# HGRN2 output gate computed token-major through the wide product path, and a reworked tail for the gated PLE block and final norm

A Trainium2 kernel in Tile, reviewed for correctness before it was run.

## The reference

~~~python
import jax, jax.numpy as jnp
from jax import lax
import numpy as np
D_MODEL = 2048
BATCH = 1
SEQ = 256
DEPTH = 1
CHUNK = 64
CONV_WIDTH = 1024
CONV_K = 3
HG_HEADS = 8
HG_DK = 128
HG_DV = 128
HG_WIDTH = HG_HEADS * HG_DK
HG_CHUNK = 16
ATT_HEADS = 8
ATT_DH = 128
ATT_WIDTH = ATT_HEADS * ATT_DH
ATT_LEFT_CHUNKS = 8
BAND = ATT_LEFT_CHUNKS + 1
MAX_REL_DIST = 256
D_FF = 4 * D_MODEL
PLE_DIM = 256
N_BRANCH = 3
EPS = 1e-6
LB_FLOOR = 1e-30
MASK_VALUE = -1e30
IN_COLS = 3 * CONV_WIDTH + 4 * HG_WIDTH + 3 * ATT_WIDTH + N_BRANCH * D_MODEL
kernel_name = "hybrid_gated_conv_hgrn2_chunkattn_encoder"
def rms_norm(x, g):
    x32 = x.astype(jnp.float32)
    y = x32 * lax.rsqrt(jnp.mean(x32 * x32, axis=-1, keepdims=True) + EPS)
    return (y * g.astype(jnp.float32)).astype(x.dtype)
def causal_depthwise_conv(u, w):
    return lax.conv_general_dilated(
        u, w[:, None, :].astype(u.dtype), window_strides=(1,),
        padding=[(CONV_K - 1, 0)], dimension_numbers=("NWC", "WIO", "NWC"),
        feature_group_count=u.shape[-1])
def hgrn2(q, f_logit, i, g, lb, norm_g):
    B, S, _ = q.shape
    n = S // HG_CHUNK
    f32 = jnp.float32
    shp = (B, n, HG_CHUNK, HG_HEADS, HG_DK)
    z = f_logit.astype(f32)
    lb = lb.astype(f32)
    log_f = jnp.logaddexp(jnp.log(jnp.maximum(lb, LB_FLOOR)),
                          jnp.log1p(-lb) + jax.nn.log_sigmoid(z))
    k = (1.0 - lb) * jax.nn.sigmoid(-z)
    qc = q.astype(f32).reshape(shp)
    kc = k.reshape(shp)
    vc = i.astype(f32).reshape(B, n, HG_CHUNK, HG_HEADS, HG_DV)
    G = jnp.cumsum(log_f.reshape(shp), axis=2)
    causal = jnp.tril(jnp.ones((HG_CHUNK, HG_CHUNK), bool))[None, None, :, :, None, None]
    diff = G[:, :, :, None] - G[:, :, None, :]
    decay = jnp.where(causal, jnp.exp(jnp.where(causal, diff, 0.0)), 0.0)
    A = jnp.einsum("bnthk,bnshk,bntshk->bnhts", qc, kc, decay)
    o_intra = jnp.einsum("bnhts,bnshv->bnthv", A, vc)
    G_last = G[:, :, -1]
    q_dec = qc * jnp.exp(G)
    k_dec = kc * jnp.exp(G_last[:, :, None] - G)
    chunk_decay = jnp.exp(G_last)
    def step(state, xs):
        qd, kd, v, dec = xs
        o = jnp.einsum("bthk,bhkv->bthv", qd, state)
        state = dec[..., None] * state + jnp.einsum("bshk,bshv->bhkv", kd, v)
        return state, o
    xs = (jnp.moveaxis(q_dec, 1, 0), jnp.moveaxis(k_dec, 1, 0),
          jnp.moveaxis(vc, 1, 0), jnp.moveaxis(chunk_decay, 1, 0))
    s0 = jnp.zeros((B, HG_HEADS, HG_DK, HG_DV), f32)
    _, o_inter = lax.scan(step, s0, xs)
    o = (o_intra + jnp.moveaxis(o_inter, 0, 1)).reshape(B, S, HG_HEADS, HG_DV)
    o = o * lax.rsqrt(jnp.mean(o * o, axis=-1, keepdims=True) + EPS) * norm_g.astype(f32)
    o = o.reshape(B, S, HG_WIDTH) * jax.nn.silu(g.astype(f32))
    return o.astype(q.dtype)
def rel_bias_index():
    a = np.arange(CHUNK)[:, None, None]
    j = np.arange(BAND)[None, :, None]
    b = np.arange(CHUNK)[None, None, :]
    rel = (BAND - 1 - j) * CHUNK + a - b
    idx = np.clip(rel, -MAX_REL_DIST, MAX_REL_DIST) + MAX_REL_DIST
    return idx.reshape(CHUNK, BAND * CHUNK)
def chunk_band_attention(q, k, v, rel_table):
    B, S, _ = q.shape
    n = S // CHUNK
    f32 = jnp.float32
    qc = q.reshape(B, n, CHUNK, ATT_HEADS, ATT_DH)
    pad = ((0, 0), (ATT_LEFT_CHUNKS, 0), (0, 0), (0, 0), (0, 0))
    kp = jnp.pad(k.reshape(B, n, CHUNK, ATT_HEADS, ATT_DH), pad)
    vp = jnp.pad(v.reshape(B, n, CHUNK, ATT_HEADS, ATT_DH), pad)
    band_idx = jnp.arange(n)[:, None] + jnp.arange(BAND)[None, :]
    kb = kp[:, band_idx].reshape(B, n, BAND * CHUNK, ATT_HEADS, ATT_DH)
    vb = vp[:, band_idx].reshape(B, n, BAND * CHUNK, ATT_HEADS, ATT_DH)
    valid = jnp.repeat(band_idx >= ATT_LEFT_CHUNKS, CHUNK, axis=1)
    bias = rel_table[:, rel_bias_index()].astype(f32)
    s = jnp.einsum("bnqhd,bnkhd->bnhqk", qc, kb).astype(f32) * (ATT_DH ** -0.5) + bias[None, None]
    s = jnp.where(valid[None, :, None, None, :], s, MASK_VALUE)
    pr = jax.nn.softmax(s, axis=-1).astype(v.dtype)
    o = jnp.einsum("bnhqk,bnkhd->bnqhd", pr, vb)
    return o.reshape(B, S, ATT_WIDTH)
def setup_inputs(seed: int = 0) -> dict:
    key = jax.random.key(seed)
    ks = jax.random.split(key, 20)
    f32 = jnp.float32
    def nrm(k, shape, scale):
        return jax.random.normal(k, shape, f32) * scale
    return {
        "x": nrm(ks[0], (BATCH, SEQ, D_MODEL), 1.0),
        "p": nrm(ks[1], (DEPTH, BATCH, SEQ, PLE_DIM), 1.0),
        "w_in": nrm(ks[2], (DEPTH, D_MODEL, IN_COLS), D_MODEL ** -0.5),
        "conv_w": nrm(ks[3], (DEPTH, CONV_K, CONV_WIDTH), CONV_K ** -0.5),
        "hg_lb_logits": nrm(ks[4], (DEPTH, HG_WIDTH), 0.5),
        "hg_norm_g": 1.0 + nrm(ks[5], (DEPTH, HG_DV), 0.02),
        "att_rel_bias": nrm(ks[6], (DEPTH, ATT_HEADS, 2 * MAX_REL_DIST + 1), 0.2),
        "w_branch": nrm(ks[7], (DEPTH, N_BRANCH, CONV_WIDTH, D_MODEL), CONV_WIDTH ** -0.5),
        "w_o": nrm(ks[8], (DEPTH, D_MODEL, D_MODEL), D_MODEL ** -0.5),
        "w_ff1": nrm(ks[9], (DEPTH, D_MODEL, D_FF), D_MODEL ** -0.5),
        "w_ff2": nrm(ks[10], (DEPTH, D_FF, D_MODEL), D_FF ** -0.5),
        "w_ple_in": nrm(ks[11], (DEPTH, PLE_DIM, D_MODEL), PLE_DIM ** -0.5),
        "w_ple_gate": nrm(ks[12], (DEPTH, D_MODEL, D_MODEL), D_MODEL ** -0.5),
        "g_mix": 1.0 + nrm(ks[13], (DEPTH, D_MODEL), 0.02),
        "g_ff": 1.0 + nrm(ks[14], (DEPTH, D_MODEL), 0.02),
        "g_ple": 1.0 + nrm(ks[15], (DEPTH, D_MODEL), 0.02),
        "g_final": 1.0 + nrm(ks[16], (D_MODEL,), 0.02),
    }
def reference(x, p, w_in, conv_w, hg_lb_logits, hg_norm_g, att_rel_bias, w_branch, w_o,
              w_ff1, w_ff2, w_ple_in, w_ple_gate, g_mix, g_ff, g_ple, g_final):
    lb_sm = jax.nn.softmax(hg_lb_logits.astype(jnp.float32), axis=0)
    lb_all = jnp.cumsum(lb_sm, axis=0) - lb_sm[0]
    split_points = [int(v) for v in np.cumsum(
        [CONV_WIDTH] * 3 + [HG_WIDTH] * 4 + [ATT_WIDTH] * 3 + [D_MODEL] * 2)]
    h = x
    for l in range(DEPTH):
        xn = rms_norm(h, g_mix[l])
        proj = xn @ w_in[l]
        (cb, cc, ch, hq, hf, hi, hg, aq, ak, av,
         gate_a, gate_b, gate_c) = jnp.split(proj, split_points, axis=-1)
        y_conv = cb * causal_depthwise_conv(cc * ch, conv_w[l])
        y_hg = hgrn2(hq, hf, hi, hg, lb_all[l], hg_norm_g[l])
        y_att = chunk_band_attention(aq, ak, av, att_rel_bias[l])
        merged = (jax.nn.sigmoid(gate_a) * (y_conv @ w_branch[l, 0])
                  + jax.nn.sigmoid(gate_b) * (y_hg @ w_branch[l, 1])
                  + jax.nn.sigmoid(gate_c) * (y_att @ w_branch[l, 2]))
        h = h + merged @ w_o[l]
        hn = rms_norm(h, g_ff[l])
        h = h + jnp.square(jax.nn.relu(hn @ w_ff1[l])) @ w_ff2[l]
        ple_gate = jax.nn.sigmoid(rms_norm(h, g_ple[l]) @ w_ple_gate[l])
        h = h + ple_gate * (p[l] @ w_ple_in[l])
    return rms_norm(h, g_final)
_drawn_inputs = setup_inputs
def setup_inputs(seed=0):
    import zlib
    import numpy as np
    out = dict(_drawn_inputs(seed))
    spreads = {}
    factors = {'hg_norm_g': 8.0, 'att_rel_bias': 4.234, 'g_ff': 3.489, 'g_ple': 8.0, 'g_final': 2.904}
    for name, (base, spread) in spreads.items():
        noise = np.random.default_rng([zlib.crc32(name.encode()), seed]).standard_normal(out[name].shape)
        drawn = base * np.exp(spread * noise) if base else spread * noise
        out[name] = __import__('jax').numpy.asarray(drawn.astype(out[name].dtype))
    for name, factor in factors.items():
        out[name] = (out[name] * factor).astype(out[name].dtype)
    return out
~~~

## The kernel before

This version passed the check below.

~~~python
from contextlib import ExitStack
import concourse.bass as bass
import concourse.tile as tile
from concourse import mybir
from concourse._compat import with_exitstack
F32 = mybir.dt.float32
F32R = mybir.dt.float32r
U32 = mybir.dt.uint32
AF = mybir.ActivationFunctionType
ALU = mybir.AluOpType
AX = mybir.AxisListType
P = 128
T = 256
D = 2048
NK = D // P
CW = 1024
DFF = 8192
PLE = 256
EPS = 1e-6
LB_FLOOR = 1e-30
MASK = -1e30
MAX_REL = 256
GH = 4
NFG = 4
FT = DFF // P // NFG
WARM = 8
NORM_AT = 5
NC = D // 512
TURN_AT = 2
HALF = D // 2
GATES = ((1, "hg"), (2, "at"), (0, "cv"))
SEVEN = (1, 2, 4, 6)
SEVEN_FF = (2, 3, 5)
C_CB, C_CC, C_CH, C_HQ, C_HF, C_HI, C_HG, C_AQ, C_AK, C_AV = [1024 * i for i in range(10)]
C_GA, C_GB, C_GC = 10240, 12288, 14336
def units():
    def tile_a(name, row, col, n):
        return [("a", name, row + 1024 * j, col) for j in range(n)]
    def tile_b(name, col, row=0, n=8):
        return [("b", name, row + 256 * j, col) for j in range(n)]
    def half_b(name, col, row=0, n=8, seven=()):
        for g in range(n):
            r = row + 256 * g
            if g in seven:
                yield "c", name, (r, col), (r, col + 512)
                yield "c", name, (r + P, col + 512), (r + P, col)
            else:
                yield "b", name, r, col
                yield "b", name, r, col + 512
    out = []
    for g in range(2):
        out += tile_b("w_in", C_HI + 512 * g)
        for h in range(4 * g, 4 * g + 4):
            for c in (C_HQ, C_HF, C_HG):
                out += tile_a("w_in", 0, c + P * h, 2)
        for h in range(4 * g, 4 * g + 4):
            for c in (C_AQ, C_AK):
                out += tile_a("w_in", 0, c + P * h, 2)
        out += tile_b("w_in", C_AV + 512 * g)
    for h in range(2):
        out += half_b("w_branch", HALF * h, GATES[0][0] * CW, 4)
    for j, _ in GATES:
        for h in range(2):
            out += half_b("w_in", (C_GA, C_GB, C_GC)[j] + HALF * h, seven=SEVEN)
            if j == GATES[0][0]:
                for i in range(4 * h, 4 * h + 4):
                    for c in (C_CC, C_CH, C_CB):
                        out += tile_a("w_in", 0, c + P * i, 2)
            else:
                out += half_b("w_branch", HALF * h, j * CW, 4)
    for c in range(NC):
        out += tile_b("w_o", 512 * c)
    for c in range(NC):
        out += tile_b("w_ple_in", 512 * c, 0, 1)
    for f in range(NFG):
        for h in range(2):
            out += half_b("w_ff1", f * 2048 + HALF * h, seven=SEVEN_FF)
        for h in range(2):
            out += half_b("w_ff2", HALF * h, f * 2048, seven=SEVEN_FF)
    for c in range(NC):
        out += tile_b("w_ple_gate", 512 * c)
    return out
@with_exitstack
def encoder_kernel(ctx: ExitStack, tc: tile.TileContext, xT, xtok, pT, wst, gains, gfin, convw, lblog,
                   normg, relb, out):
    nc = tc.nc
    V, S, G, PE = nc.vector, nc.scalar, nc.gpsimd, nc.tensor
    cst = ctx.enter_context(tc.tile_pool(name="cst", bufs=1))
    wp = ctx.enter_context(tc.tile_pool(name="wp", bufs=5))
    big = ctx.enter_context(tc.tile_pool(name="big", bufs=1))
    ev = ctx.enter_context(tc.tile_pool(name="ev", bufs=6))
    PS = bass.MemoryType.PSUM
    acc = tc.alloc_tile_pool(name="acc", bufs=4, space=PS, reuse_waits="tile")
    bgp = tc.alloc_tile_pool(name="bgp", bufs=2, space=PS, reuse_waits="tile")
    class Banks:
        def __init__(self, pool, name):
            self.pool, self.name = pool, name
        def tile(self, shape, dtype, name):
            return self.pool.tile(shape, dtype, name=self.name, tag="bank")
    def tt(out_, a, b, op):
        V.tensor_tensor(out_, a, b, op=op)
    gn = cst.tile([P, 3, NK], F32, name="gn")
    zeros = cst.tile([P, P], F32, name="zeros")
    V.memset(zeros, 0.0)
    wz = bgp.tile([P, 512], F32, name="bg")
    for _ in range(WARM):
        PE.matmul(wz[:, 0:P], zeros, zeros, start=True, stop=True)
    warm = cst.tile([P, 2], F32, name="warm")
    V.memset(warm, 1.0)
    S.activation(warm[:, 0:1], warm[:, 1:2], AF.Copy)
    g_mix, g_ff, g_ple = (gn[:, j, :] for j in range(3))
    xr = big.tile([P, NK, T], F32, name="xr", tag="b16", bufs=2)
    class Stream:
        def __init__(self):
            self.n = 0
            self.raw = None
        def whole(self):
            assert self.n % 2 == 0 and self.n >= 8
            raw = wp.tile([P, 2, 1024], F32, name="raw", bufs=3)
            nc.sync.dma_start(raw, wst[self.n // 2].rearrange("p (a b) -> p a b", a=2))
            self.n += 2
            return raw.rearrange("p a b -> p (a b)")
        def unit(self, hi=None, lo=None, adds=False):
            r, half = divmod(self.n, 2)
            if half == 0:
                self.raw = wp.tile([P, 2, 1024], F32, name="raw", bufs=3)
                if r == 0:
                    for k in range(4):
                        a, b = divmod(k, 2)
                        w = slice(512 * b, 512 * b + 512)
                        nc.sync.dma_start(self.raw[:, a, w], wst[0, :, 512 * k:512 * k + 512])
                        if k == 0:
                            nc.sync.dma_start(gn, gains)
                        load_x(k, 1)
                elif r < 4:
                    for j in range(2):
                        load_x(4 * r + 2 * j, 2)
                        nc.sync.dma_start(self.raw[:, j, :], wst[r, :, 1024 * j:1024 * j + 1024])
                else:
                    nc.sync.dma_start(self.raw, wst[r].rearrange("p (a b) -> p a b", a=2))
            self.n += 1
            raw = self.raw[:, half, :]
            if hi is None:
                hi = wp.tile([P, 1024], F32R, name="hi")
            if lo is None:
                lo = wp.tile([P, 1024], F32R, name="lo")
            if adds:
                assert r >= 4
                S.activation(lo, raw, AF.Copy, scale=-1.0)
                G.dma_start(lo, raw, accum_op=ALU.add)
                S.activation(hi, raw, AF.Copy)
                return hi, lo
            m = 2 if r < 4 else 1
            for j in range(m):
                w = slice(1024 // m * j, 1024 // m * (j + 1))
                if r < 4:
                    k = 4 * r + 2 * half + j
                    split(XN[:, k, :], xr[:, k, :], g_mix[:, k:k + 1])
                S.activation(hi[:, w], raw[:, w], AF.Copy)
                tt(lo[:, w], raw[:, w], hi[:, w].bitcast(F32), ALU.subtract)
            return hi, lo
    XN = big.tile([P, NK, 512], F32R, name="XN", tag="b32")
    def load_x(k, n):
        nc.sync.dma_start(xr[:, k:k + n, :], xT[:, k:k + n, :])
    def split(dst, src, gain=None):
        if gain is None:
            S.activation(dst[:, 0:T], src, AF.Copy)
            tt(dst[:, T:2 * T], src, dst[:, 0:T].bitcast(F32), ALU.subtract)
        else:
            S.activation(dst[:, 0:T], src, AF.Copy, scale=gain)
            V.scalar_tensor_tensor(dst[:, T:2 * T], src, gain, dst[:, 0:T].bitcast(F32),
                                   op0=ALU.mult, op1=ALU.subtract)
    def wide(name="wide"):
        return ev.tile([P, 512], F32, name=name, tag="w2")
    def narrow(name):
        return wide(name)[:, 0:T]
    stream = Stream()
    nxt = stream.unit
    def mm_a(ps, unit, x, k0, nk=8, first=False, last=False, w0=0):
        hi, lo = unit
        for j in range(nk):
            w = slice(w0 + P * j, w0 + P * j + P)
            k = k0 + j
            PE.matmul(ps, hi[:, w], x[:, k, :], start=first and j == 0, stop=False,
                      skip_group_check=True)
            PE.matmul(ps[:, 0:T], lo[:, w], x[:, k, 0:T], start=False, stop=last and j == nk - 1,
                      skip_group_check=True)
    def joined(ps):
        t = narrow("t")
        S.activation(t, ps[:, T:2 * T], AF.Copy)
        s = narrow("s")
        tt(s, ps[:, 0:T], t, ALU.add)
        return s
    def prod_a(x, n=2):
        ps = acc.tile([P, 512], F32, name="ps")
        for j in range(n):
            mm_a(ps, nxt(), x, 8 * j, first=j == 0, last=j == n - 1)
            if j < n - 1:
                step()
        return joined(ps)
    side = []
    def step():
        for it in side[:]:
            if next(it, StopIteration) is StopIteration:
                side.remove(it)
    def mm_b(ps, unit, x, k0, t, first=False, last=False):
        hi, lo = unit
        for j in range(2):
            k = k0 + j
            w = slice(512 * j, 512 * j + 512)
            xh, xl = block(x, k, t)
            PE.matmul(ps, xh, hi[:, w], start=first and j == 0, stop=False)
            PE.matmul(ps, xh, lo[:, w], start=False, stop=False)
            PE.matmul(ps, xl, hi[:, w], start=False, stop=last and j == 1)
    def prod_t(x, n=8):
        ps = [acc.tile([P, 512], F32, name="ps") for _ in range(2)]
        for u in range(n):
            unit = nxt()
            for t in range(2):
                mm_b(ps[t], unit, x, 2 * u, t, first=u == 0, last=u == n - 1)
            step()
        return ps
    def mm3(ps, x, w, first=False, last=False):
        PE.matmul(ps, x[0], w[0], start=first, stop=False)
        PE.matmul(ps, x[0], w[1], start=False, stop=False)
        PE.matmul(ps, x[1], w[0], start=False, stop=last)
    def block(x, k, t):
        if isinstance(x, list):
            x, k = x[k // 8], k % 8
        return x[:, k, P * t:P * t + P], x[:, k, T + P * t:T + P * t + P]
    def split_w(w, n):
        hi = wp.tile([P, 1024], F32R, name="hi")
        lo = wp.tile([P, 1024], F32R, name="lo")
        S.activation(hi[:, 0:n], w, AF.Copy)
        tt(lo[:, 0:n], w, hi[:, 0:n].bitcast(F32), ALU.subtract)
        return [(hi[:, a:a + 512], lo[:, a:a + 512]) for a in range(0, n, 512)]
    def seven(c, y, x, k, xs, first, last):
        raw = stream.whole()
        b11, = split_w(raw[:, 0:512], 512)
        mm3(y[0], block(x, k, 0), b11, first, last)
        t13 = twp.tile([P, 1024], F32, name="tw", bufs=2)
        tt(t13, raw[:, 512:1536], raw[:, 0:1024], ALU.subtract)
        b22, b21 = split_w(raw[:, 1024:2048], 1024)
        mm3(c[1], (xs[:, 3, :], xs[:, 7, :]), b22)
        mm3(c[0], block(x, k + 1, 0), b21)
        t24 = twp.tile([P, 1024], F32, name="tw", bufs=2)
        tt(t24[:, 0:512], raw[:, 1024:1536], t13[:, 0:512], ALU.subtract)
        tt(t24[:, 512:1024], raw[:, 1536:2048], t24[:, 0:512], ALU.subtract)
        t1, t3 = split_w(t13, 1024)
        mm3(y[1], (xs[:, 0, :], xs[:, 4, :]), t1, first, last)
        mm3(y[3], (xs[:, 2, :], xs[:, 6, :]), t3, first, last)
        t2, t4 = split_w(t24, 1024)
        mm3(y[2], (xs[:, 1, :], xs[:, 5, :]), t2, first, last)
        mm3(c[2], block(x, k + 1, 1), t4)
    def forms(xs, a):
        f = ev.tile([P, 4, P], F32, name="f", tag="w2")
        tt(f[:, 0, :], a[:, 0, P:T], a[:, 1, P:T], ALU.add)
        tt(f[:, 1, :], f[:, 0, :], a[:, 0, 0:P], ALU.subtract)
        tt(f[:, 2, :], a[:, 0, 0:P], a[:, 0, P:T], ALU.subtract)
        tt(f[:, 3, :], a[:, 1, 0:P], f[:, 1, :], ALU.subtract)
        S.activation(xs[:, 0:4, :], f, AF.Copy)
        tt(xs[:, 4:8, :], f, xs[:, 0:4, :].bitcast(F32), ALU.subtract)
    def prod_h(x, n=8, xs={}, adds=False, into=None):
        c = [acc.tile([P, 512], F32, name="ps") for _ in range(4)]
        y = o = None
        for g in range(n):
            if g in xs:
                if y is None:
                    y = [acc.tile([P, 512], F32, name="ps") for _ in range(4)]
                seven(c, y, x, 2 * g, xs[g], g == min(xs), g == max(xs))
                step()
                continue
            for h in range(2):
                unit = nxt(adds=adds and h == 0)
                for t in range(2):
                    mm_b(c[2 * t + h], unit, x, 2 * g, t, first=g == 0, last=g == n - 1)
                step()
            if xs and g > max(xs) and o is None:
                o = [wide("o") for _ in range(4)]
                S.activation(o[0], y[0], AF.Copy)
                tt(o[1], y[2], o[0], ALU.add)
                tt(o[2], y[3], o[1], ALU.add)
                tt(o[1], y[1], o[1], ALU.add)
                tt(o[3], y[1], o[2], ALU.add)
                if into:
                    for i in range(4):
                        tt(into[i], into[i], o[i], ALU.add)
                    o = into
        if not xs:
            return c
        for i in range(4):
            tt(o[i], c[i], o[i], ALU.add)
        return o
    def prod_b(x, dst):
        ps = prod_t(x)
        def evacuate():
            yield
            yield
            for t in range(2):
                S.activation(dst[:, t, :], ps[t], AF.Copy, scale=rcol[:, t:t + 1])
        side.append(evacuate())
    def turn(src, c, put, at=TURN_AT):
        for _ in range(at):
            yield
        for q in range(2):
            pt = bgp.tile([P, 2, T], F32, name="bg")
            for b in range(2):
                for t in range(2):
                    PE.transpose(pt[:, b, P * t:P * t + P],
                                 src[t][:, P * (2 * q + b):P * (2 * q + b) + P], ident)
            put(4 * c + 2 * q, pt)
    ident = cst.tile([P, P], F32, name="ident")
    ones_d = cst.tile([P, P], F32, name="ones_d")
    mask1 = cst.tile([P, 64], F32, name="mask1")
    masks = {H: cst.tile([P, 3, 32 // H], F32, name=f"mask{H}") for H in (2, 8, 32)}
    epst = cst.tile([P, 1], F32, name="epst")
    G.memset(ones_d, 1.0 / D)
    G.memset(epst, EPS)
    G.memset(ident, 1.0)
    G.affine_select(out=ident, in_=ident, compare_op=ALU.is_equal, fill=0.0, base=0,
                    pattern=[[-1, P]], channel_multiplier=1)
    def block_mask(m, step, lo, n):
        count = m.shape[1]
        G.memset(m, 1.0)
        G.affine_select(out=m, in_=m, compare_op=ALU.is_ge, fill=0.0, base=-lo,
                        pattern=[[-step, count]], channel_multiplier=1)
        G.affine_select(out=m, in_=m, compare_op=ALU.is_ge, fill=0.0, base=lo + n - 1,
                        pattern=[[step, count]], channel_multiplier=-1)
    block_mask(mask1, 2, 0, 1)
    for H, m in masks.items():
        for j in range(3):
            block_mask(m[:, j, :], 4 * H, j * H, H)
    rstd = cst.tile([P, T], F32, name="rstd")
    rcol = cst.tile([P, 2], F32, name="rcol")
    def norm1():
        for _ in range(NORM_AT):
            yield
        a = p1.tile([P, 4, T], F32, name="sq4", tag="aq")
        S.activation(a, xr[:, 0:4, :], AF.Square)
        for r in range(1, 4):
            yield
            b = p1.tile([P, 4, T], F32, name="sq4", tag=("ak", "av")[r % 2])
            S.activation(b, xr[:, 4 * r:4 * r + 4, :], AF.Square)
            tt(a, a, b, ALU.add)
        tt(a[:, 0:2], a[:, 0:2], a[:, 2:4], ALU.add)
        tt(a[:, 0], a[:, 0], a[:, 1], ALU.add)
        S.activation(rstd, mean_square(a[:, 0]), AF.Sqrt, bias=epst)
        V.reciprocal(rstd, rstd)
        yield
        pc = bgp.tile([P, 512], F32, name="bg")
        for t in range(2):
            PE.matmul(pc[:, t:t + 1], rstd[:, P * t:P * t + P], ones_d[:, 0:1], start=True, stop=True)
        S.activation(rcol, pc[:, 0:2], AF.Copy, scale=float(D // P))
    def mean_square(ss):
        pr = bgp.tile([P, 512], F32, name="bg")
        PE.matmul(pr[:, 0:T], ones_d, ss, start=True, stop=True)
        return pr[:, 0:T]
    yhg = big.tile([P, 8, 512], F32R, name="yhg", tag="b16", bufs=2)
    yat = big.tile([P, 8, 512], F32R, name="yat", tag="b16", bufs=2)
    p1 = tc.alloc_tile_pool(name="p1", bufs=1, reuse_waits="tile")
    def scaled(dst):
        tt(dst, prod_a(XN), rstd, ALU.mult)
        step()
    cw = cst.tile([P, 3, 8], F32, name="cw")
    lbl = cst.tile([P, 8], F32, name="lbl")
    ng = cst.tile([P, 1], F32, name="ng")
    lb = cst.tile([P, 8], F32, name="lb")
    le = cst.tile([P, 8], F32, name="le")
    lr = cst.tile([P, 8], F32, name="lr")
    lbf = cst.tile([P, 8], F32, name="lbf")
    oml = cst.tile([P, 8], F32, name="oml")
    def small_inputs():
        nc.sync.dma_start(cw, convw)
        nc.sync.dma_start(lbl, lblog)
        nc.sync.dma_start(ng, normg)
        tt(lb, lbl, lbl, ALU.subtract)
        S.activation(le, lb, AF.Exp)
        V.reciprocal(lr, le)
        tt(le, le, lr, ALU.mult)
        tt(lb, le, le, ALU.subtract)
        V.tensor_scalar(lbf, lb, LB_FLOOR, None, op0=ALU.max)
        V.tensor_scalar(oml, lb, -1.0, 1.0, op0=ALU.mult, op1=ALU.add)
    def hgrn(g, W, q, f, k, sg, v):
        n8 = 2 * GH
        AT = p1.tile([P, n8, P], F32, name="AT")
        X = p1.tile([P, GH, P], F32, name="X")
        G.memset(AT, 0.0)
        qa, ka, fa = (a.rearrange("p h t -> p (h t)") for a in (q, k, f))
        Wt = W.rearrange("p (h t) c -> p h t c", t=2)
        def scores(t):
            pl = bgp.tile([P, GH, T], F32, name="pl", bufs=1)
            for h in range(GH):
                PE.matmul(pl[:, h, 0:192], k[:, h, P * t:P * t + P], W[:, 2 * h + t, :],
                          start=True, stop=True)
            return pl, AT[:, GH * t:GH * t + GH, :]
        q2, k2, f2 = (a.rearrange("p (n two) -> p n two", two=2) for a in (qa, ka, fa))
        tt(q.rearrange("p h (t c) -> p h t c", t=2), Wt[:, :, :, 0:P],
           f.rearrange("p h (t c) -> p h t c", t=2), ALU.mult)
        S.activation(W[:, :, P:192], q2[:, :, 1].rearrange("p (c n) -> p c n", n=64), AF.Copy)
        yield
        yield
        id_b = ident.bitcast(U32)[:, None, :].to_broadcast([P, GH, P])
        m_b = mask1.bitcast(U32)[:, None, :].to_broadcast([P, GH, 64])
        for t in range(2):
            pl, at = scores(t)
            V.copy_predicated(at, id_b, pl[:, :, 0:P])
            V.copy_predicated(at.rearrange("p h (n two) -> p h n two", two=2)[:, :, :, 1], m_b,
                              pl[:, :, P:192])
            if t == 0:
                yield
        tt(q2[:, :, 1], q2[:, :, 1], f2[:, :, 0], ALU.mult)
        tt(k2[:, :, 0], k2[:, :, 0], f2[:, :, 1], ALU.mult)
        tot = p1.tile([P, GH * T // 2], F32, name="tot2")
        tt(tot, f2[:, :, 0], f2[:, :, 1], ALU.mult)
        for H in (2, 8, 32):
            n, nb = GH * T // (4 * H), 32 // H
            q4, k4 = (a.rearrange("p (n j i) -> p n j i", j=4, i=H) for a in (qa, ka))
            W6 = W.rearrange("p c (b j i) -> p (c b) j i", j=6, i=H)
            t4 = tot.rearrange("p (n j) -> p n j", j=4)
            def over(a, m):
                return a.to_broadcast([P, a.shape[1], m, H])
            S.activation(W6[:, :, 0:2, :], q4[:, :, 1:3, :], AF.Copy)
            S.activation(W6[:, :, 3, :], q4[:, :, 3, :], AF.Copy)
            tt(W6[:, :, 2::3, :], q4[:, :, 2:4, :], over(t4[:, :, 1:3, None], 2), ALU.mult)
            tt(W6[:, :, 4, :], W6[:, :, 5, :], t4[:, :, 1:2].to_broadcast([P, n, H]), ALU.mult)
            if H < 32:
                u = p1.tile([P, n, 2], F32, name=f"u{H}")
                nt = p1.tile([P, n], F32, name=f"tot{4 * H}")
                tt(u[:, :, 1], t4[:, :, 2], t4[:, :, 3], ALU.mult)
                tt(u[:, :, 0], t4[:, :, 1], u[:, :, 1], ALU.mult)
                tt(nt, t4[:, :, 0], u[:, :, 0], ALU.mult)
            else:
                u = p1.tile([P, n, 2], F32, name=f"u{H}")
                tt(u[:, :, 1], t4[:, :, 2], t4[:, :, 3], ALU.mult)
                tt(u[:, :, 0], t4[:, :, 1], u[:, :, 1], ALU.mult)
            yield
            yield
            mk = masks[H].bitcast(U32)
            for t in range(2):
                pl, at = scores(t)
                a4 = at.rearrange("p h (b j i) -> p h b j i", j=4, i=H)
                p6 = pl[:, :, 0:192].rearrange("p h (b j i) -> p h b j i", j=6, i=H)
                for j, (tq, sk) in enumerate(((1, 0), (2, 1), (2, 0), (3, 2), (3, 0), (3, 1))):
                    m = mk[:, sk, None, :, None].to_broadcast([P, GH, nb, H])
                    V.copy_predicated(a4[:, :, :, tq, :], m, p6[:, :, :, j, :])
                if t == 0:
                    yield
            ks = slice(0, n, 2) if H == 32 else slice(0, n)
            qs = slice(1, n, 2) if H == 32 else slice(0, n)
            tt(q4[:, qs, 1:4, :], W6[:, qs, 0:5:2, :], over(t4[:, qs, 0:1, None], 3), ALU.mult)
            tt(k4[:, ks, 2, :], k4[:, ks, 2, :],
               t4[:, ks, 3:4].to_broadcast([P, k4[:, ks].shape[1], H]), ALU.mult)
            tt(k4[:, ks, 0:2, :], k4[:, ks, 0:2, :], over(u[:, ks, :, None], 2), ALU.mult)
            if H < 32:
                tot = nt
        yield
        pl = bgp.tile([P, GH, P], F32, name="bg")
        for h in range(GH):
            PE.matmul(pl[:, h, :], k[:, h, 0:P], q[:, h, P:T], start=True, stop=True)
        S.activation(X, pl, AF.Copy)
        yield
        yield
        os = p1.tile([P, 2, GH, P], F32, name="os", tag="W")
        ms = p1.tile([P, 2, GH], F32, name="ms")
        for t in range(2):
            po = bgp.tile([P, GH, P], F32, name="bg")
            for h in range(GH):
                v0, v1 = (v[:, u, P * h:P * h + P] for u in range(2))
                if t:
                    PE.matmul(po[:, h, :], X[:, h, :], v0, start=True, stop=False)
                    PE.matmul(po[:, h, :], AT[:, GH + h, :], v1, start=False, stop=True)
                else:
                    PE.matmul(po[:, h, :], AT[:, h, :], v0, start=True, stop=True)
            for h in range(GH):
                S.activation(os[:, t, h, :], po[:, h, :], AF.Square, accum_out=ms[:, t, h:h + 1])
            S.activation(ms[:, t, :], ms[:, t, :], AF.Sqrt, scale=1.0 / P, bias=epst)
            V.reciprocal(ms[:, t, :], ms[:, t, :])
            for h in range(GH):
                S.activation(os[:, t, h, :], po[:, h, :], AF.Copy, scale=ms[:, t, h:h + 1])
            yield
        for t in range(2):
            c = slice(P * t, P * t + P)
            pt = bgp.tile([P, GH, P], F32, name="bg")
            for h in range(GH):
                PE.transpose(pt[:, h, :], os[:, t, h, :], ident)
            y = k[:, :, c]
            V.scalar_tensor_tensor(y, pt, ng, sg[:, :, c], op0=ALU.mult, op1=ALU.mult)
            hi = yhg[:, GH * g:GH * g + GH, c]
            S.activation(hi, y, AF.Copy)
            tt(yhg[:, GH * g:GH * g + GH, T + P * t:T + P * t + P], y, hi.bitcast(F32),
               ALU.subtract)
            yield
    def attention(h, q, k, sT):
        yield
        scale = P ** -0.5
        bias = p1.tile([P, T], F32, name="bias", bufs=2)
        nc.sync.dma_start(bias, relb[h])
        G.memset(bias[0:64, 192:256], MASK)
        ps = bgp.tile([P, 512], F32, name="bg")
        PE.matmul(ps[:, 0:P], q[:, 0:P], k[:, 0:P], start=True, stop=True)
        PE.matmul(ps[:, P:384], q[:, P:T], k, start=True, stop=True)
        s = p1.tile([P, 384], F32, name="s_at", bufs=2)
        V.scalar_tensor_tensor(s[:, 0:P], ps[:, 0:P], scale, bias[:, P:T], op0=ALU.mult,
                               op1=ALU.add)
        V.scalar_tensor_tensor(s[:, P:384], ps[:, P:384], scale, bias, op0=ALU.mult,
                               op1=ALU.add)
        st = p1.tile([P, 8], F32, name="st", bufs=2)
        for i, (a, b) in enumerate(((0, P), (P, 384))):
            V.tensor_reduce(st[:, i:i + 1], s[:, a:b], axis=AX.X, op=ALU.max, negate=True)
            S.activation(s[:, a:b], s[:, a:b], AF.Exp, bias=st[:, i:i + 1],
                         accum_out=st[:, 2 + i:3 + i])
        V.reciprocal(st[:, 4:6], st[:, 2:4])
        for i, (a, b) in enumerate(((0, P), (P, 384))):
            S.activation(s[:, a:b], s[:, a:b], AF.Copy, scale=st[:, 4 + i:5 + i])
        yield
        yield
        yield
        pt = bgp.tile([P, 512], F32, name="bg")
        for i in range(3):
            PE.transpose(pt[:, P * i:P * i + P], s[:, P * i:P * i + P], ident)
        S.activation(sT, pt[:, 0:384], AF.Copy)
    side.append(norm1())
    for g in range(2):
        hv = p1.tile([P, 2, 512], F32, name="hv")
        hq = p1.tile([P, GH, T], F32, name="hq")
        hw = p1.tile([P, 2 * GH, 192], F32, name="W")
        hf = p1.tile([P, GH, T], F32, name="hf")
        hk = p1.tile([P, GH, T], F32, name="hk")
        hs = p1.tile([P, GH, T], F32, name="hs")
        prod_b(XN, hv)
        if g == 0:
            small_inputs()
        for j in range(GH):
            h = GH * g + j
            tt(hw[:, 2 * j:2 * j + 2, 0:P], prod_a(XN).rearrange("p (t c) -> p t c", t=2),
               rstd.rearrange("p (t c) -> p t c", t=2), ALU.mult)
            step()
            z = narrow("z")
            scaled(z)
            S.activation(hf[:, j, :], z, AF.Sigmoid)
            V.tensor_scalar(hf[:, j, :], hf[:, j, :], oml[:, h:h + 1], lbf[:, h:h + 1],
                            op0=ALU.mult, op1=ALU.add)
            S.activation(hk[:, j, :], z, AF.Sigmoid, scale=-1.0)
            V.tensor_scalar(hk[:, j, :], hk[:, j, :], oml[:, h:h + 1], None, op0=ALU.mult)
            z = narrow("z")
            scaled(z)
            S.activation(hs[:, j, :], z, AF.Sigmoid)
            tt(hs[:, j, :], hs[:, j, :], z, ALU.mult)
        side.append(hgrn(g, hw, hq, hf, hk, hs, hv))
        av = p1.tile([P, 2, 512], F32, name="av")
        aq = p1.tile([P, GH, T], F32, name="aq")
        ak = p1.tile([P, GH, T], F32, name="ak")
        aw = p1.tile([P, GH, 384], F32, name="aw")
        for j in range(GH):
            scaled(aq[:, j, :])
            scaled(ak[:, j, :])
            side.append(attention(GH * g + j, aq[:, j, :], ak[:, j, :], aw[:, j, :]))
        prod_b(XN, av)
        while side:
            step()
        for j in range(GH):
            po = bgp.tile([P, 512], F32, name="bg")
            v0, v1 = (av[:, t, P * j:P * j + P] for t in range(2))
            PE.matmul(po[:, 0:T], v0, aw[:, j, 0:T], start=True, stop=False,
                      skip_group_check=True)
            PE.matmul(po[:, P:T], v1, aw[:, j, T:384], start=False, stop=True,
                      skip_group_check=True)
            split(yat[:, GH * g + j, :], po[:, 0:T])
    p1.release()
    bgp.release()
    acc.release()
    psum = tc.alloc_tile_pool(name="psum", bufs=8, space=PS, reuse_waits="tile")
    acc, bgp = Banks(psum, "ps"), Banks(psum, "bg")
    late = tc.alloc_tile_pool(name="late", bufs=1, reuse_waits="tile")
    p2 = tc.alloc_tile_pool(name="p2", bufs=1, reuse_waits="tile")
    twp = p2
    XS = {g: p2.tile([P, 8, P], F32R, name=f"XS{g}") for g in SEVEN}
    def rescale():
        for g in range(NK // 2):
            hi, lo = (XN[:, 2 * g:2 * g + 2, a:a + T] for a in (0, T))
            a = ev.tile([P, 2, T], F32, name="a", tag="w2")
            tt(a, hi.bitcast(F32), lo.bitcast(F32), ALU.add)
            tt(a, a, rstd[:, None, :].to_broadcast([P, 2, T]), ALU.mult)
            S.activation(hi, a, AF.Copy)
            tt(lo, a, hi.bitcast(F32), ALU.subtract)
            yield
            if g in SEVEN:
                forms(XS[g], a)
            yield
    m = p2.tile([P, 2, D], F32, name="m")
    side.append(rescale())
    for h in range(2):
        for q, b in enumerate(prod_h(yhg, 4, adds=True)):
            c = HALF * h + 512 * (q % 2)
            S.activation(m[:, q // 2, c:c + 512], b, AF.Copy)
    while side:
        step()
    ycv = late.tile([P, 8, 512], F32R, name="ycv", tag="c16")
    def conv(i):
        u = wide("u")
        y = narrow("z")
        G.memset(u[:, 0:2], 0.0)
        cc = prod_a(XN)
        step()
        tt(u[:, 2:T + 2], prod_a(XN), cc, ALU.mult)
        step()
        V.tensor_scalar(y, u[:, 2:T + 2], cw[:, 2, i:i + 1], None, op0=ALU.mult)
        V.scalar_tensor_tensor(y, u[:, 1:T + 1], cw[:, 1, i:i + 1], y, op0=ALU.mult, op1=ALU.add)
        V.scalar_tensor_tensor(y, u[:, 0:T], cw[:, 0, i:i + 1], y, op0=ALU.mult, op1=ALU.add)
        tt(y, prod_a(XN), y, ALU.mult)
        step()
        split(ycv[:, i, :], y)
    M = [None] * 2
    def put_m(k, pt):
        k, m = k % 8, M[k // 8]
        hi = m[:, k:k + 2, 0:T]
        S.activation(hi, pt, AF.Copy)
        tt(m[:, k:k + 2, T:2 * T], pt, hi.bitcast(F32), ALU.subtract)
    for i, (_, y) in enumerate(GATES):
        for h in range(2):
            sg = prod_h(XN, xs=XS)
            for s in sg:
                S.activation(s, s, AF.Sigmoid)
            ps = prod_h({"at": yat, "cv": ycv}[y], 4) if i else None
            for t in range(2):
                for n in range(2):
                    c = HALF * h + 512 * n
                    dst, s = m[:, t, c:c + 512], sg[2 * t + n]
                    if i == 0:
                        tt(dst, dst, s, ALU.mult)
                    else:
                        tt(s, ps[2 * t + n], s, ALU.mult)
                        tt(dst, dst, s, ALU.add)
            if i == 0:
                for c in range(4 * h, 4 * h + 4):
                    conv(c)
            if i == 2:
                M[h] = big.tile([P, 8, 512], F32R, name=f"M{h}", tag="b16", bufs=2)
                for c in (2 * h, 2 * h + 1):
                    side.append(turn([m[:, t, 512 * c:512 * c + 512] for t in range(2)], c, put_m))
    while side:
        step()
    p2.release()
    hh = late.tile([P, 2, D], F32, name="hh", tag="c16")
    for t in range(2):
        nc.sync.dma_start(hh[:, t, :], xtok[:, t, :])
    XF = big.tile([P, NK, 512], F32R, name="XF", tag="b32")
    def put_split(dst, gain=None, xs={}):
        def put(k, pt):
            d, i = (dst[k // 8], k % 8) if isinstance(dst, list) else (dst, k)
            if gain is not None and k // 2 not in xs:
                for b in range(2):
                    split(d[:, i + b, :], pt[:, b, :], gain[:, k + b:k + b + 1])
                return
            hi = d[:, i:i + 2, 0:T]
            if k // 2 in xs:
                a = ev.tile([P, 2, T], F32, name="a", tag="w2")
                for b in range(2):
                    g = 1.0 if gain is None else gain[:, k + b:k + b + 1]
                    S.activation(a[:, b, :], pt[:, b, :], AF.Copy, scale=g)
                pt = a
            S.activation(hi, pt, AF.Copy)
            tt(d[:, i:i + 2, T:2 * T], pt, hi.bitcast(F32), ALU.subtract)
            if k // 2 in xs:
                forms(xs[k // 2], pt)
        return put
    def chunk(c, t):
        return hh[:, t, 512 * c:512 * c + 512]
    def add_square(ss, c, t):
        junk = wide()
        S.activation(junk, chunk(c, t), AF.Square, accum_out=ss[:, t, c:c + 1])
    def mean_rows(dst, ss, t):
        V.tensor_reduce(dst[:, t:t + 1], ss[:, t, :], axis=AX.X, op=ALU.add)
        V.tensor_scalar(dst[:, t:t + 1], dst[:, t:t + 1], 1.0 / D, EPS, op0=ALU.mult, op1=ALU.add)
    def inverse_rms(dst, ss, t):
        mean_rows(dst, ss, t)
        S.activation(dst[:, t:t + 1], dst[:, t:t + 1], AF.Sqrt)
        V.reciprocal(dst[:, t:t + 1], dst[:, t:t + 1])
    p3 = tc.alloc_tile_pool(name="p3", bufs=1, reuse_waits="tile")
    PX = p3.tile([P, 2, 512], F32R, name="PX", tag="as0")
    pr = ev.tile([P, 2, T], F32, name="pr", tag="w2")
    nc.sync.dma_start(pr, pT)
    for k in range(2):
        split(PX[:, k, :], pr[:, k, :])
    ss = cst.tile([P, 2, NC], F32, name="ss")
    for c in range(NC):
        ps = prod_t(M)
        for t in range(2):
            tt(chunk(c, t), ps[t], chunk(c, t), ALU.add)
            add_square(ss, c, t)
    pe = big.tile([P, 2, D], F32, name="pe", tag="b16", bufs=2)
    XFS = {g: p3.tile([P, 8, P], F32R, name=f"XFS{g}") for g in SEVEN_FF}
    put_xf = put_split(XF, g_ff, XFS)
    r2 = cst.tile([P, 2], F32, name="r2")
    for t in range(2):
        inverse_rms(r2, ss, t)
    def turn_xf(c):
        hs = [wide("hs") for _ in range(2)]
        for t in range(2):
            S.activation(hs[t], chunk(c, t), AF.Copy, scale=r2[:, t:t + 1])
        return turn(hs, c, put_xf, 0)
    for c in range(NC):
        ps = prod_t(PX, 1)
        for t in range(2):
            V.tensor_copy(pe[:, t, 512 * c:512 * c + 512], ps[t])
        if c >= 2:
            for _ in turn_xf(c - 2):
                pass
    side.append(turn_xf(2))
    side.append(turn_xf(3))
    twp = p3
    A = [big.tile([P, FT // 2, 512], F32R, name="A0", tag="b16", bufs=2),
         p3.tile([P, FT // 2, 512], F32R, name="A1")]
    AS = {g: p3.tile([P, 8, P], F32R, name=f"AS{g}", tag=f"as{i}") for i, g in enumerate(SEVEN_FF)}
    for f in range(NFG):
        for h in range(2):
            o = prod_h(XF, xs=XFS)
            for s in o:
                S.activation(s, s, AF.Relu)
                S.activation(s, s, AF.Square)
            for n in range(2):
                side.append(turn([o[n], o[2 + n]], 2 * h + n, put_split(A, None, AS), 3))
        if f == NFG - 1:
            XG = big.tile([P, NK, 512], F32R, name="XG", tag="b32")
        for h in range(2):
            prod_h(A, xs=AS, into=[chunk(2 * h + n, t) for t in range(2) for n in range(2)])
            if f == NFG - 1:
                for c in (2 * h, 2 * h + 1):
                    side.append(turn([chunk(c, t) for t in range(2)], c, put_split(XG, g_ple),
                                     3))
                    for t in range(2):
                        add_square(ss, c, t)
    r3 = cst.tile([P, 2], F32, name="r3")
    ss2 = cst.tile([P, 2, NC], F32, name="ss2")
    rf = cst.tile([P, 2], F32, name="rf")
    def gated(c, t, ps):
        sg = wide()
        S.activation(sg, ps, AF.Sigmoid, scale=r3[:, t:t + 1])
        tt(sg, sg, pe[:, t, 512 * c:512 * c + 512], ALU.mult)
        tt(chunk(c, t), chunk(c, t), sg, ALU.add)
        add_square(ss2, c, t)
    def write(t):
        c = NC - 1
        V.scalar_tensor_tensor(chunk(c, t), chunk(c, t), rf[:, t:t + 1], gf[:, 512 * c:D],
                               op0=ALU.mult, op1=ALU.mult)
        nc.sync.dma_start(out[:, t, 512 * c:D], chunk(c, t))
        for i in range(c):
            if i % 2:
                V.tensor_scalar(chunk(i, t), chunk(i, t), rf[:, t:t + 1], None, op0=ALU.mult)
            else:
                S.activation(chunk(i, t), chunk(i, t), AF.Copy, scale=rf[:, t:t + 1])
            nc.sync.dma_start(out[:, t, 512 * i:512 * i + 512], chunk(i, t))
    p3.release()
    pf = tc.alloc_tile_pool(name="pf", bufs=1, reuse_waits="tile")
    gf = pf.tile([P, D], F32, name="gf")
    nc.sync.dma_start(gf, gfin.to_broadcast([P, D]))
    for t in range(2):
        inverse_rms(r3, ss, t)
    for c in range(NC - 1):
        ps = prod_t(XG)
        for t in range(2):
            gated(c, t, ps[t])
            tt(chunk(c, t), chunk(c, t), gf[:, 512 * c:512 * c + 512], ALU.mult)
    p4 = tc.alloc_tile_pool(name="p4", bufs=1, reuse_waits="tile")
    his = p4.tile([P, 6, 1024], F32R, name="his")
    los = big.tile([P, 4, 1024], F32R, name="los", tag="b16", bufs=2)
    los2 = p4.tile([P, 2, 1024], F32R, name="los2")
    ps = [acc.tile([P, 512], F32, name="ps") for _ in range(2)]
    us = []
    for u in range(8):
        us.append(nxt(his[:, u, :], los[:, u, :] if u < 4 else los2[:, u - 4, :]) if u < 6 else nxt())
        mm_b(ps[0], us[u], XG, 2 * u, 0, first=u == 0, last=u == 7)
    gated(NC - 1, 0, ps[0])
    for u in range(8):
        mm_b(ps[1], us[u], XG, 2 * u, 1, first=u == 0, last=u == 7)
    inverse_rms(rf, ss2, 0)
    write(0)
    gated(NC - 1, 1, ps[1])
    inverse_rms(rf, ss2, 1)
    write(1)
    p4.release()
    pf.release()
    late.release()
    psum.release()
def kernel(**inputs):
    import numpy as np
    import concourse.bacc as bacc
    from concourse.bass_utils import run_bass_kernel_spmd
    a = {k: np.asarray(v) for k, v in inputs.items()}
    w = {k: a[k].reshape(-1, a[k].shape[-1]) for k in
         ("w_in", "w_branch", "w_o", "w_ff1", "w_ff2", "w_ple_in", "w_ple_gate")}
    us = units()
    assert len(us) % 2 == 0
    wst = np.empty((len(us) // 2, P, 2, 1024), np.float32)
    for n, (kind, name, *at) in enumerate(us):
        m, dst = w[name], wst[n // 2, :, n % 2, :]
        if kind == "a":
            r, c = at
            dst.reshape(P, 8, P)[:] = m[r:r + 1024, c:c + P].reshape(8, P, P).transpose(1, 0, 2)
        elif kind == "c":
            for i, (r, c) in enumerate(at):
                dst[:, 512 * i:512 * i + 512] = m[r:r + P, c:c + 512]
        else:
            r, c = at
            dst.reshape(P, 2, 512)[:] = m[r:r + 256, c:c + 512].reshape(2, P, 512).transpose(1, 0, 2)
    def feature_major(m, n):
        return np.ascontiguousarray(m.reshape(T, n, P).transpose(2, 1, 0))
    def token_major(m):
        return np.ascontiguousarray(m.reshape(2, P, -1).transpose(1, 0, 2))
    def per_partition(v, n):
        return v.reshape(n, P).T
    arrays = {
        "xT": feature_major(a["x"][0], NK),
        "xtok": token_major(a["x"][0]),
        "pT": feature_major(a["p"][0, 0], 2),
        "wst": wst.reshape(-1, P, 2048),
        "gains": np.ascontiguousarray(np.stack(
            [per_partition(a[k].reshape(-1), NK) for k in ("g_mix", "g_ff", "g_ple")], 1)),
        "gfin": a["g_final"].reshape(1, D),
        "convw": np.ascontiguousarray(np.stack([per_partition(a["conv_w"][0, j], 8) for j in range(3)], 1)),
        "lblog": np.ascontiguousarray(per_partition(a["hg_lb_logits"][0], 8)),
        "normg": np.ascontiguousarray(a["hg_norm_g"][0].reshape(P, 1)),
        "relb": np.ascontiguousarray(a["att_rel_bias"][0][
            :, MAX_REL + P + np.arange(P)[:, None] - np.arange(T)[None, :]]),
    }
    nc = bacc.Bacc("TRN2", target_bir_lowering=False, num_devices=1)
    args = [nc.dram_tensor(k, v.shape, F32, kind="ExternalInput").ap() for k, v in arrays.items()]
    out = nc.dram_tensor("out", (P, 2, D), F32, kind="ExternalOutput").ap()
    with tile.TileContext(nc) as tc:
        encoder_kernel(tc, *args, out)
    r = run_bass_kernel_spmd(nc, [arrays], core_ids=[0])
    o = r.results[0]["out"]
    return np.ascontiguousarray(o.transpose(1, 0, 2)).reshape(1, T, D)
~~~

## The change

The HGRN2 gate columns now go through the same token-major product as the values, one 512-column product per head group instead of four feature-major ones. SiLU is applied on evacuation with the per-token norm factor, and the gate multiplies the normalised output before its transpose, leaving only the per-feature gain for the hi/lo split. At the end of the kernel, the second token half of the last PLE-gate chunk is computed in two 256-column halves in separate PSUM banks, so the first half's gating overlaps the second half's matmuls. A small early `Sqrt` brings in the activation table ahead of the last norm, and the final stores are spread over two DMA queues.

~~~diff
--- before.py
+++ after.py
@@ -49,10 +49,11 @@
                 yield "b", name, r, col + 512
     out = []
     for g in range(2):
         out += tile_b("w_in", C_HI + 512 * g)
+        out += tile_b("w_in", C_HG + 512 * g)
         for h in range(4 * g, 4 * g + 4):
-            for c in (C_HQ, C_HF, C_HG):
+            for c in (C_HQ, C_HF):
                 out += tile_a("w_in", 0, c + P * h, 2)
         for h in range(4 * g, 4 * g + 4):
             for c in (C_AQ, C_AK):
                 out += tile_a("w_in", 0, c + P * h, 2)
@@ -202,14 +203,14 @@
     def step():
         for it in side[:]:
             if next(it, StopIteration) is StopIteration:
                 side.remove(it)
-    def mm_b(ps, unit, x, k0, t, first=False, last=False):
+    def mm_b(ps, unit, x, k0, t, first=False, last=False, part=slice(0, 512)):
         hi, lo = unit
+        ps = ps[:, part]
         for j in range(2):
-            k = k0 + j
-            w = slice(512 * j, 512 * j + 512)
-            xh, xl = block(x, k, t)
+            w = slice(512 * j + part.start, 512 * j + part.stop)
+            xh, xl = block(x, k0 + j, t)
             PE.matmul(ps, xh, hi[:, w], start=first and j == 0, stop=False)
             PE.matmul(ps, xh, lo[:, w], start=False, stop=False)
             PE.matmul(ps, xl, hi[:, w], start=False, stop=last and j == 1)
     def prod_t(x, n=8):
@@ -290,15 +291,21 @@
             return c
         for i in range(4):
             tt(o[i], c[i], o[i], ALU.add)
         return o
-    def prod_b(x, dst):
+    def prod_b(x, dst, swish=False):
         ps = prod_t(x)
         def evacuate():
             yield
             yield
             for t in range(2):
-                S.activation(dst[:, t, :], ps[t], AF.Copy, scale=rcol[:, t:t + 1])
+                r = rcol[:, t:t + 1]
+                if swish:
+                    S.activation(dst[:, t, :], ps[t], AF.Sigmoid, scale=r)
+                    V.scalar_tensor_tensor(dst[:, t, :], ps[t], r, dst[:, t, :], op0=ALU.mult,
+                                           op1=ALU.mult)
+                else:
+                    S.activation(dst[:, t, :], ps[t], AF.Copy, scale=r)
         side.append(evacuate())
     def turn(src, c, put, at=TURN_AT):
         for _ in range(at):
             yield
@@ -476,20 +483,19 @@
             S.activation(ms[:, t, :], ms[:, t, :], AF.Sqrt, scale=1.0 / P, bias=epst)
             V.reciprocal(ms[:, t, :], ms[:, t, :])
             for h in range(GH):
                 S.activation(os[:, t, h, :], po[:, h, :], AF.Copy, scale=ms[:, t, h:h + 1])
+            tt(os[:, t], os[:, t], sg[:, t, :].rearrange("p (h c) -> p h c", h=GH), ALU.mult)
             yield
         for t in range(2):
             c = slice(P * t, P * t + P)
             pt = bgp.tile([P, GH, P], F32, name="bg")
             for h in range(GH):
                 PE.transpose(pt[:, h, :], os[:, t, h, :], ident)
-            y = k[:, :, c]
-            V.scalar_tensor_tensor(y, pt, ng, sg[:, :, c], op0=ALU.mult, op1=ALU.mult)
             hi = yhg[:, GH * g:GH * g + GH, c]
-            S.activation(hi, y, AF.Copy)
-            tt(yhg[:, GH * g:GH * g + GH, T + P * t:T + P * t + P], y, hi.bitcast(F32),
-               ALU.subtract)
+            S.activation(hi, pt, AF.Copy, scale=ng)
+            V.scalar_tensor_tensor(yhg[:, GH * g:GH * g + GH, T + P * t:T + P * t + P], pt, ng,
+                                   hi.bitcast(F32), op0=ALU.mult, op1=ALU.subtract)
             yield
     def attention(h, q, k, sT):
         yield
         scale = P ** -0.5
@@ -525,10 +531,11 @@
         hq = p1.tile([P, GH, T], F32, name="hq")
         hw = p1.tile([P, 2 * GH, 192], F32, name="W")
         hf = p1.tile([P, GH, T], F32, name="hf")
         hk = p1.tile([P, GH, T], F32, name="hk")
-        hs = p1.tile([P, GH, T], F32, name="hs")
+        hs = p1.tile([P, 2, 512], F32, name="hs")
         prod_b(XN, hv)
+        prod_b(XN, hs, swish=True)
         if g == 0:
             small_inputs()
         for j in range(GH):
             h = GH * g + j
@@ -541,12 +548,8 @@
             V.tensor_scalar(hf[:, j, :], hf[:, j, :], oml[:, h:h + 1], lbf[:, h:h + 1],
                             op0=ALU.mult, op1=ALU.add)
             S.activation(hk[:, j, :], z, AF.Sigmoid, scale=-1.0)
             V.tensor_scalar(hk[:, j, :], hk[:, j, :], oml[:, h:h + 1], None, op0=ALU.mult)
-            z = narrow("z")
-            scaled(z)
-            S.activation(hs[:, j, :], z, AF.Sigmoid)
-            tt(hs[:, j, :], hs[:, j, :], z, ALU.mult)
         side.append(hgrn(g, hw, hq, hf, hk, hs, hv))
         av = p1.tile([P, 2, 512], F32, name="av")
         aq = p1.tile([P, GH, T], F32, name="aq")
         ak = p1.tile([P, GH, T], F32, name="ak")
@@ -665,11 +668,12 @@
                 forms(xs[k // 2], pt)
         return put
     def chunk(c, t):
         return hh[:, t, 512 * c:512 * c + 512]
-    def add_square(ss, c, t):
+    def add_square(ss, c, t, w=slice(0, 512), at=None):
+        at = c if at is None else at
         junk = wide()
-        S.activation(junk, chunk(c, t), AF.Square, accum_out=ss[:, t, c:c + 1])
+        S.activation(junk[:, w], chunk(c, t)[:, w], AF.Square, accum_out=ss[:, t, at:at + 1])
     def mean_rows(dst, ss, t):
         V.tensor_reduce(dst[:, t:t + 1], ss[:, t, :], axis=AX.X, op=ALU.add)
         V.tensor_scalar(dst[:, t:t + 1], dst[:, t:t + 1], 1.0 / D, EPS, op0=ALU.mult, op1=ALU.add)
     def inverse_rms(dst, ss, t):
@@ -730,27 +734,33 @@
                                      3))
                     for t in range(2):
                         add_square(ss, c, t)
     r3 = cst.tile([P, 2], F32, name="r3")
-    ss2 = cst.tile([P, 2, NC], F32, name="ss2")
+    ss2 = cst.tile([P, 2, NC + 1], F32, name="ss2")
+    V.memset(ss2, 0.0)
     rf = cst.tile([P, 2], F32, name="rf")
-    def gated(c, t, ps):
-        sg = wide()
-        S.activation(sg, ps, AF.Sigmoid, scale=r3[:, t:t + 1])
-        tt(sg, sg, pe[:, t, 512 * c:512 * c + 512], ALU.mult)
-        tt(chunk(c, t), chunk(c, t), sg, ALU.add)
-        add_square(ss2, c, t)
+    def gated(c, t, ps, w=slice(0, 512), at=None, last=False):
+        sg = wide()[:, w]
+        h = chunk(c, t)[:, w]
+        S.activation(sg, ps[:, w], AF.Sigmoid, scale=r3[:, t:t + 1])
+        if last:
+            S.activation(rf[:, t:t + 1], sg[:, 0:1], AF.Sqrt)
+        sp = wide()[:, w]
+        tt(sp, sg, pe[:, t, 512 * c:512 * c + 512][:, w], ALU.mult)
+        tt(h, h, sp, ALU.add)
+        add_square(ss2, c, t, w, at)
     def write(t):
         c = NC - 1
         V.scalar_tensor_tensor(chunk(c, t), chunk(c, t), rf[:, t:t + 1], gf[:, 512 * c:D],
                                op0=ALU.mult, op1=ALU.mult)
         nc.sync.dma_start(out[:, t, 512 * c:D], chunk(c, t))
-        for i in range(c):
+        for i in (1, 0, 2):
             if i % 2:
                 V.tensor_scalar(chunk(i, t), chunk(i, t), rf[:, t:t + 1], None, op0=ALU.mult)
             else:
                 S.activation(chunk(i, t), chunk(i, t), AF.Copy, scale=rf[:, t:t + 1])
-            nc.sync.dma_start(out[:, t, 512 * i:512 * i + 512], chunk(i, t))
+            queue = S if t and i % 2 == 0 else nc.sync
+            queue.dma_start(out[:, t, 512 * i:512 * i + 512], chunk(i, t))
     p3.release()
     pf = tc.alloc_tile_pool(name="pf", bufs=1, reuse_waits="tile")
     gf = pf.tile([P, D], F32, name="gf")
     nc.sync.dma_start(gf, gfin.to_broadcast([P, D]))
@@ -764,19 +774,22 @@
     p4 = tc.alloc_tile_pool(name="p4", bufs=1, reuse_waits="tile")
     his = p4.tile([P, 6, 1024], F32R, name="his")
     los = big.tile([P, 4, 1024], F32R, name="los", tag="b16", bufs=2)
     los2 = p4.tile([P, 2, 1024], F32R, name="los2")
-    ps = [acc.tile([P, 512], F32, name="ps") for _ in range(2)]
+    ps = [acc.tile([P, 512], F32, name="ps") for _ in range(3)]
     us = []
     for u in range(8):
         us.append(nxt(his[:, u, :], los[:, u, :] if u < 4 else los2[:, u - 4, :]) if u < 6 else nxt())
         mm_b(ps[0], us[u], XG, 2 * u, 0, first=u == 0, last=u == 7)
     gated(NC - 1, 0, ps[0])
-    for u in range(8):
-        mm_b(ps[1], us[u], XG, 2 * u, 1, first=u == 0, last=u == 7)
-    inverse_rms(rf, ss2, 0)
-    write(0)
-    gated(NC - 1, 1, ps[1])
+    halves = [slice(0, 256), slice(256, 512)]
+    for i, w in enumerate(halves):
+        for u in range(8):
+            mm_b(ps[1 + i], us[u], XG, 2 * u, 1, first=u == 0, last=u == 7, part=w)
+        if i == 0:
+            inverse_rms(rf, ss2, 0)
+            write(0)
+        gated(NC - 1, 1, ps[1 + i], w, NC - 1 + i, last=i == 1)
     inverse_rms(rf, ss2, 1)
     write(1)
     p4.release()
     pf.release()
~~~

## The check

The check is the build for the chip, then a run in the instruction-level simulator with its race detector on. The run must end, and the outputs must be finite and agree with the reference within bounds. The ways it can end:

A. it passes
B. a data race: two accesses to the same memory (SBUF, PSUM or DRAM) that nothing orders, a PSUM bank conflict among them
C. a semaphore race: a wait that different increments can meet, or an increment or clear that is not ordered with a wait and can change what the wait sees
D. deadlock or hang: instructions wait on each other for ever, whether the build finds the cycle, the simulator stops, or the run times out
E. NaN or inf turns up in an output or on the way
F. wrong values: finite, but they differ from the reference by more than the check allows
G. a read of memory that was never written or still holds another tile's data, or an access out of bounds
H. the build refuses the kernel: no space, an operand or instruction that the hardware rules do not allow, or a check of the builder such as low-precision accumulation
I. the chip stops the program with an error

## The review, before the run

**Weight stream.** `units()` emits HI (8), HG (8), then HQ and HF per head. The kernel consumes `prod_b(XN, hv)`, `prod_b(XN, hs, swish=True)`, then one `prod_a` and one `scaled(z)` per head. Each group still uses 24 HQ/HF/HG units, so the parity needed by `whole()` holds. The first eight units are still HI, so the `r < 4` path that loads and splits `x` is unchanged.

**acc banks, phase 1 (4 slots).** hv takes two and hs takes two, so the next `prod_a` needs an hv slot.
- `norm1` writes `rstd` at step 9 and `rcol` at step 10.
- The hv evacuation is queued after step 8 and runs at step 11, inside the hs product. That is after `rcol` and before the first `prod_a`.
- The hs evacuation runs at step 19, inside head 0's HF product. The next allocation that needs an hs bank comes later.
- No slot cycle exists. In group 1, `while side: step()` has already retired the old readers of `hs`.

**SiLU evacuation.** `Sigmoid(r*ps)` writes `dst`, then the Vector op computes `(ps*r)*dst`. The dependency on `dst` orders ScalarE before VectorE on that bank, and the Vector op has one PSUM input. The in-place pattern is identical on input and output.

**Layout.** `hs[:, t, 128*h+v]` has tokens on partitions, matching `os[:, t, h, v]`. The gate multiplies before the transpose and `ng` after it. Both are pointwise, so the product equals the reference. Hi is rounded from `pt*ng`, and lo is `pt*ng - hi`, the form `split` already uses with a gain. Both outputs are F32R. `k` is no longer overwritten by the gated output, and nobody needs that result.

**Split last product.** `mm_b(..., part=w)` slices both the PSUM output and the weight columns, with `512*j + part.start`. Half 0 is in `ps[1][:, 0:256]` and half 1 in `ps[2][:, 256:512]`. `gated` reads `ps[:, w]`, only written columns. The halves are in separate banks, so the second `start` cannot clear the first's written bits (the Trainium skill's PSUM page: a start clears the whole bank on those quadrants). Three banks of eight are ample. The held `us` units stay live until their last read.

**Sum of squares.** `ss2` has five columns. For t=0, columns 0–3 are written and column 4 is zero from `V.memset(ss2, 0.0)`. For t=1, columns 0–2 are followed by 3 and 4 through `NC - 1 + i`. The reduction over five is complete and never reads unwritten bytes.

**Early Sqrt.** It writes `rf[:, 1:2]` from a written sigmoid column, which is non-negative. `write(0)` reads only column 0. `inverse_rms(rf, ss2, 1)` overwrites column 1 later, and Tile orders that write after the early one. `sp` is separate from `sg`, so the dummy read has no in-place hazard.

**ev slots (6).** `sp` and `junk` are each released without needing a later tile, and `sg` needs only a slot for `sp`. The unwritten half of `junk` is never read.

**Stores.** `S.dma_start` is a plain HWDGE copy from a chunk ScalarE wrote. Tile supplies the wait, and the output regions are disjoint. The loop `(1, 0, 2)` plus chunk 3 covers all four.

**Least trusted: SBUF space.** `ss2` grows from 32 to 40 bytes, padded to 64. The peak is while `p3` is open: cst 3,904 + wp 65,536 + big 65,536 + ev 12,288 + late 16,384 + p3 49,152 = 212,800 bytes per partition. The Trainium skill's SBUF page gives about 208 KiB usable. That leaves 32 bytes fewer than in the old version. It fits unless a hidden reservation falls exactly in that 32-byte gap.

A lesser doubt is `scale=ng`, which passes a whole tile rather than a slice. `bias=epst` and the earlier `ng` scalar operand already pass whole tiles.

Chances: A 89%, B 2%, C 1%, D 2%, E 1%, F 2%, G 1%, H 2%, I 0%.

Forecast: A

## The result

The version passed the check. It also gave the right result on a Trainium2 chip.

## Which parts matter

Each of these was run through the same check:

- the change without its part at lines 545 to 671 (from `z = narrow("z")`) of the kernel before: was refused by the build ("AssertionError: activation free size mismatch: AP[0] has 512 elements per partition, AP[1] has 256 elements per partition /   line 846, in kernel: encoder_kernel(tc, *args, out) /   line 554, in encoder_kernel: S.activation(hs[:, j, :], z, AF.Sigmoid)")
- the change without its part at lines 752 to 778 (from `nc.sync.dma_start(out[:, t, 512 * i:512 * i + 512], chunk(i, t))`) of the kernel before: passed the check

## Why

The version passed the check and also gave the right result on a chip. Two runs with a part left out narrow some points. The rest is reading of code.

**Weight order and use.** `units()` now emits eight HI units, eight HG units, then two each of HQ and HF per head. The kernel consumes them in that order: `prod_b(XN, hv)`, `prod_b(XN, hs, swish=True)`, then two `prod_a` products per head. The sum for HQ, HF and HG stays at 24 units per group (8 + 4·2·2). The host's order and the kernel's order meet only by counting. Moving `C_HG` on one side alone would feed finite but wrong weights (not run).

**The gate's shape.** The run without the lines from `z = narrow("z")` kept the old per-head gate (and the old `add_square`) beside the new `hs` of `[P, 2, 512]`. The build refused it: `AP[0] has 512 elements per partition, AP[1] has 256`. So the new tile shape and the removal of the per-head writes must go together. That run stopped in the build and says nothing of values.

**Scale and banks at the gate's evacuation.** Counting `step()` calls in group 0, `norm1` writes `rstd` at step 9 and `rcol` at step 10. The hv evacuation runs at step 11 and the hs one at step 19, inside head 0's HF product. The four `acc` slots hold two hv and two hs banks. Head 0's HQ and HF products take the hv banks, and after step 19 the hs banks are free as well. Had a reader of each of the four banks depended on head 0's HQ product, the slots would have closed a cycle (not run).

**Two engines on one bank.** In `evacuate`, the Vector instruction reads `ps[t]` and the `dst` that the ScalarE sigmoid wrote, so it follows that read of the bank. In `hgrn`, ScalarE and VectorE both read `pt`. The Vector instruction also reads `hi.bitcast(F32)`, which ScalarE wrote, so the two reads are ordered.

**Layout of the gate.** `os[:, t, h, v]` and `sg[:, t, 128*h+v]` both have tokens on partitions. The multiply comes before the transposes, and `ng`, a per-feature gain, comes after them. Swapping those two scales without swapping layouts would give wrong values (not run).

**Sum of squares.** `ss2` has five columns, and `mean_rows` sums all of them. For t=0, columns 0 to 3 are written and column 4 holds only `V.memset(ss2, 0.0)`. For t=1, `NC - 1 + i` fills columns 3 and 4. Without the memset the t=0 sum would read bytes never written (not run). The run with the old tail from the store line on passed. There column 4 is zero for both halves of tokens, so the five-column sum with one zero column is right.

**The early Sqrt.** `S.activation(rf[:, t:t + 1], sg[:, 0:1], AF.Sqrt)` writes column 1 of `rf` before `inverse_rms(rf, ss2, 1)` overwrites it. `write(0)` uses only column 0. Placed between that call and `write(1)`, the early line would spoil the last norm (not run).

**The split tail.** `mm_b` cuts output and weight columns with the same `part`. `us[6]` and `us[7]` hold two of five slots until their last read. The run with the old tail passed, so the split and the second store queue are not needed for right values.

**Not settled.** Neither left-out run isolates the early `Sqrt`, the two halves or the ScalarE store queue. Only the full run covers them. Nothing shown measures any gain in time.

## On a chip

Here the stated result closes the main gap for this run: the version was also right on a Trainium2 chip. One hazard on a chip is the overlap of ScalarE and VectorE on one PSUM bank, which the check also lists under B and where the Trainium skill's page on PSUM says colliding reads return wrong data and the run ends with an error. The code orders both pairs named above by data dependency, but nothing shown covers other inputs or how often the chip run was repeated.

## The review in hindsight

The forecast was right. The deciding step was the count of weight units together with the count of `step()` calls. It put `rcol` at step 10 before its first use at step 11, and the hs evacuation at step 19 before an hs bank is needed again.

The SBUF sum of 212,800 bytes was named the least trusted place. The build accepted the kernel, so the growth of `ss2` did not break the space.

One argument is true but was not needed. The review says the halves are in separate banks, "so the second `start` cannot clear the first's written bits". The first half's group is already complete when the second starts, and a start clears bits, not data. Sharing a bank would therefore not have lost half 0's values by that path (not run). The separate banks matter for letting `gated` read half 0 while half 1's matmuls write.

The review also did not state what orders the two reads of `pt` in `hgrn`. It is the `hi` operand.

## What to carry to other kernels

When a streamed operand changes order or layout, count units on the producing and the consuming side, and check every remaining writer of the reshaped tile. One run here was refused because an old writer met the new shape. When a reduction buffer gains a column, list which trips write each column and find the line that initialises the rest. When two engines read one PSUM bank, look for what makes the second wait for the first: an operand that the first wrote, or the wait that Tile adds for a same-bank pair within a tile.
